# A change to a kernel

A Trainium2 kernel in raw Bass. Each change is traced through the code before it is run; then its result is given, and at the end why.

## The inputs

From the reference program:

~~~python
D_MODEL = 1024
BATCH = 1
SEQ = 256
DEPTH = 2
N_META = 16
EPS = 1e-6
SSD_D_INNER = 2 * D_MODEL
SSD_HEAD_DIM = 64
SSD_HEADS = SSD_D_INNER // SSD_HEAD_DIM
SSD_GROUPS = 8
SSD_HPG = SSD_HEADS // SSD_GROUPS
SSD_STATE = 128
SSD_CONV = 4
SSD_CHUNK = 128
SSD_CONV_DIM = SSD_D_INNER + 2 * SSD_GROUPS * SSD_STATE
SSD_IN_DIM = SSD_D_INNER + SSD_CONV_DIM + SSD_HEADS
MLA_HEADS = 16
MLA_NOPE = 64
MLA_ROPE = 32
MLA_V = 64
MLA_QK = MLA_NOPE + MLA_ROPE
MLA_Q_RANK = 384
MLA_KV_RANK = 256
MLA_IN_DIM = MLA_Q_RANK + MLA_KV_RANK + MLA_ROPE
ROPE_THETA = 10000.0
ATTN_BLOCK = 128
D_FF = 4 * D_MODEL
N_SSD_LAYERS = (DEPTH + 1) // 2
N_MLA_LAYERS = DEPTH // 2
N_MEM = 256
RMS_EPS = 1e-6
N_SUBNORMS = 6
ML_HEADS = 4
ML_QK_DIM = D_MODEL // 2 // ML_HEADS
ML_V_DIM = D_MODEL // ML_HEADS
ML_CHUNK = 64
ML_GATE_CAP = 15.0
ML_IN_WIDTH = 2 * ML_HEADS * ML_QK_DIM + 2 * D_MODEL + 2 * ML_HEADS
SB_HEADS = 16
SB_HEAD_DIM = D_MODEL // SB_HEADS
SB_BLOCK = 128
XA_HEADS = 4
def setup_inputs(seed=0):
    out = dict(first_inputs(seed))
    for name, value in second_inputs(seed + 1).items():
        if name != "x":
            out[name + "_2"] = value
    return out
def setup_inputs(seed=0):
    import zlib
    import numpy as np
    out = dict(_drawn_inputs(seed))
    spreads = {}
    factors = {'ssd_norm': 2.672,
     'mla_q_a_norm': 8.0,
     'mla_kv_a_norm': 8.0,
     'mla_q_norm': 8.0,
     'mla_k_norm': 8.0,
     'mem_norm_gain_2': 28.159,
     'ml_head_gain_2': 51.136,
     'norm_gains_2': 4.818}
    for name, (base, spread) in spreads.items():
        noise = np.random.default_rng([zlib.crc32(name.encode()), seed]).standard_normal(out[name].shape)
        drawn = base * np.exp(spread * noise) if base else spread * noise
        out[name] = __import__('jax').numpy.asarray(drawn.astype(out[name].dtype))
    for name, factor in factors.items():
        out[name] = (out[name] * factor).astype(out[name].dtype)
    return out
~~~

## The kernel

This version passes the check below. Parts that the changes do not touch are left out, as marked.

~~~python
from contextlib import ExitStack
import concourse.bass as bass
from concourse import mybir
ALU = mybir.AluOpType
ACT = mybir.ActivationFunctionType
AX = mybir.AxisListType
F32 = mybir.dt.float32
F32R = mybir.dt.float32r
T1 = 272
T2 = 256
NMETA = 16
TILES = [(0, 16), (16, 128), (144, 128)]
LATENT = (3, 4, 5, 0, 1, 2)
QUART = [(0, 6), (6, 6), (12, 5), (17, 5)]
LOGS = "natural_log_exp_and_others"
EXPS = "exp_and_others"
COLS = {}
# ... lines 18 to 32 stand in the diff
    "gate": 8, "mlin": 8, "mlo": 8, "sbqkv": 8, "sbo": 8,
    "xq0": 8, "xkv0": 8, "xo0": 8, "xq1": 8, "xkv1": 8, "xo1": 8, "gu0": 8, "gu1": 8,
    "fd0_6": 6, "fd0_5": 5, "fd1_6": 6, "fd1_5": 5,
}
NRAW = 4
NWS = 4
LEAD = 3
# ... lines 40 to 70 left out
AT = {b: i for i, b in enumerate(PLAN)}
# ... lines 72 to 92 left out
    def then_inc(self, sem, n):
        return self
class Queue:
    def __init__(self, eng):
        self.eng, self.seen, self.i, self.fed, self.tab, self.root = eng, {}, 0, 0, "", None
    def wait_ge(self, sem, n):
        if self.eng is None:
            return
        assert n >= 1, sem.name
        if self.seen.get(sem.name, 0) < n:
            self.seen[sem.name] = n
            self.eng.wait_ge(sem, n)
    def block(self, name, r, m):
        i = self.i
        assert PLAN[i] == (name, r, m), (PLAN[i], name, r, m)
        self.i += 1
        return i
    def matmul(self, o, l, r, start, stop, skip=False):
        return self.eng.matmul(o, l, r, start=start, stop=stop, skip_group_check=skip) if self.eng else Nothing()
    def transpose(self, o, i, ident):
        return self.eng.transpose(o, i, ident) if self.eng else Nothing()
    def activation(self, o, i, f, scale=1.0, bias=0.0, accum=None):
        if self.eng is None:
            return Nothing()
        if accum is None:
            return self.eng.activation(o, i, f, bias=bias, scale=scale)
        return self.eng.activation(o, i, f, bias=bias, scale=scale, accum_out=accum)
# ... lines 120 to 124 left out
    def tt(self, o, a, b, op):
        return self.eng.tensor_tensor(o, a, b, op) if self.eng else Nothing()
# ... lines 127 to 132 left out
    def stt(self, o, a, s, b, op0, op1):
        if self.eng is None:
            return Nothing()
        return self.eng.scalar_tensor_tensor(out=o, in0=a, scalar=s, in1=b, op0=op0, op1=op1)
    def copy(self, o, a):
        return self.eng.tensor_copy(o, a) if self.eng else Nothing()
# ... lines 139 to 142 left out
    def scan(self, o, a, b, v, op0, op1):
        return self.eng.tensor_tensor_scan(o, a, b, v, op0, op1) if self.eng else Nothing()
# ... lines 145 to 148 left out
def bc(ap, n):
    return ap.unsqueeze(1).broadcast_to([ap.shape[0], n, ap.shape[1]])
def bl(ap, n):
    return ap.unsqueeze(2).broadcast_to([ap.shape[0], ap.shape[1], n])
def build_program(nc, cpack, xin, memin, W, out):
    with ExitStack() as ctx:
        def sb(name, shape, dt=F32):
            return ctx.enter_context(nc.sbuf_tensor(name, shape, dt))
        def sem(name):
            return ctx.enter_context(nc.semaphore(name))
        sigs = []
        def sig(name):
            sigs.append(Sig(sem(name)))
            return sigs[-1]
        cp = sb("cp", [128, NCOL])
        def cc(name, i=0, w=None, p0=0, p1=128):
            a, full = COLS[name]
            return cp[p0:p1, a + i:a + i + (full - i if w is None else w)]
        X = sb("X", [128, 8, T1])
        HNH = sb("HNH", [128, 8, T1], F32R)
        HNL = sb("HNL", [128, 8, T1], F32R)
# ... lines 170 to 180 left out
        banks = [ctx.enter_context(nc.psum_tensor(f"pb{i}", [128, 512], F32)) for i in range(8)]
        SUMS = banks[7]
        RST, RPO, RR2, RKV, RG0, RG1 = range(6)
        def row(n, T):
            return Rbuf[:, n, 0:T]
        at = [0]
        def carve(*shape):
            n = 1
            for s in shape:
                n *= s
            a = SCR[:, at[0]:at[0] + n]
            at[0] += n
            assert at[0] <= 16128, at[0]
            if len(shape) == 2:
                return a.rearrange("p (a b) -> p a b", b=shape[1])
            if len(shape) == 3:
                return a.rearrange("p (a b c) -> p a b c", b=shape[1], c=shape[2])
            return a
# ... lines 199 to 203 left out
        hi, lo = sig("w_high"), sig("w_low")
        use = sig("block_done")
        evd, eva = sig("evicted_dve"), sig("evicted_act")
# ... lines 207 to 209 left out
        lnr, rough, nw, rms = sig("ln_of_sum"), sig("rms_rough"), sig("newton_step"), sig("rms_done")
        ah, al = sig("as_high"), sig("as_low")
        xpd, xpp = sig("x_added_dve"), sig("x_added_pool")
        def act_split(q, i):
            while q.fed < min(i + LEAD + 1, len(PLAN)):
                j = q.fed
                q.fed += 1
                n = KC[PLAN[j][0]] * 128
                q.wait_ge(s_raw[j % NRAW], 16 * (j // NRAW + 1))
                if j >= NWS:
                    q.wait_ge(*use[j - NWS])
                q.activation(WH[:, j % NWS, 0:n], RAW[:, j % NRAW, 0:n], ACT.Copy).then_inc(*hi(j))
        def dve_split(q, i):
            while q.fed < min(i + LEAD_LO + 1, len(PLAN)):
                j = q.fed
                q.fed += 1
                n = KC[PLAN[j][0]] * 128
                q.wait_ge(*hi[j])
                q.tt(WL[:, j % NWS, 0:n], RAW[:, j % NRAW, 0:n], WH[:, j % NWS, 0:n].bitcast(F32),
                     ALU.subtract).then_inc(*lo(j))
        def load(q, j):
            name, r, m = PLAN[j]
            if j >= NRAW:
                q.wait_ge(*lo[j - NRAW])
            q.dma(RAW[:, j % NRAW, 0:KC[name] * 128], W[name][r, m]).then_inc(s_raw[j % NRAW], 16)
        def bank_of(i):
            name, r, m = PLAN[i]
            if name == "wqb":
                return banks[m // 2 % 2]
# ... lines 239 to 245 stand in the diff
            if name == "wqb":
                if m > 3:
                    if m % 2 == 0:
                        q.wait_ge(*qsq[m // 2 - 2])
                else:
                    q.wait_ge(*eva[AT["wk", 0, 7]])
            elif name == "mlao" and m < 3:
                q.wait_ge(*qsq[7])
                q.wait_ge(*kw[15])
            elif name == "mlao" and m == 3:
                q.wait_ge(*ex[14])
            elif AT["ssd", 0, FIRST] <= i - 3 <= AT["ssd", 0, 47]:
                q.wait_ge(*ssd_read(i - 4))
            elif (name, m) in MEMBANK:
                for w in v_free(name, m):
                    q.wait_ge(*w)
            elif i > AT["mlin", 0, 23]:
                q.wait_ge(*evicted(max(j for j in range(i - 12, i) if bank_of(j) is bank_of(i))))
            elif i >= 3:
                q.wait_ge(*evicted(i - 3))
        def pe_block(q, name, r, m, T, xs):
            i = q.block(name, r, m)
            pe_bank_free(q, i)
            q.wait_ge(*lo[i])
            pe_chunks(q, i, T, xs, 0, KC[name])
        def pe_chunks(q, i, T, xs, k0, k1):
            o = bank_of(i)[:, 0:T]
            kc = KC[PLAN[i][0]]
            for k in range(k0, k1):
                xh, xl, ready = xs[k]
                wh = WH[:, i % NWS, k * 128:(k + 1) * 128]
                wl = WL[:, i % NWS, k * 128:(k + 1) * 128]
                q.wait_ge(*ready)
                q.matmul(o, wh, xh, k == 0, False)
                q.matmul(o, wh, xl, False, False)
                t = q.matmul(o, wl, xh, False, k == kc - 1)
                if k == kc - 1:
                    t.then_inc(*use(i))
        def act_block(q, name, r, m, T):
            i = q.block(name, r, m)
            act_split(q, i)
            return i, bank_of(i)[:, 0:T]
# ... lines 288 to 291 left out
        def hn_chunks(key):
            T = NORMS[key][3]
            return [(HNH[:, c, 0:T], HNL[:, c, 0:T], hn[key, c]) for c in range(8)]
        def as_chunks(tag, c0, n, T, by=1):
            return [(ASH[:, c0 + c, 0:T], ASL[:, c0 + c, 0:T], al[tag, c // by]) for c in range(n)]
        def pe_product(q, key, k, T, free):
# ... lines 298 to 307 left out
            if k == 0 and free:
                q.wait_ge(*free)
# ... lines 310 to 322 left out
        def pe_rest(q, key, T, free=None):
# ... lines 324 to 329 left out
        def pool_pair(q, key, c, T):
            if c % 2 and c < 6:
                q.wait_ge(*square[key, c])
                q.tt(SQ[:, c - 1, 0:T], SQ[:, c - 1, 0:T], SQ[:, c, 0:T], ALU.add).then_inc(*pair(key, c // 2))
        def pool_chain(q, key, c, T):
            if 0 < c < CHAINED[key]:
# ... lines 336 to 338 left out
                q.tt(SQ[:, 0, 0:T], SQ[:, 0, 0:T], SQ[:, c, 0:T], ALU.add).then_inc(*added(key, c))
# ... lines 340 to 342 left out
        def act_table(q, key, r, T, D, free=None, eps=None):
            q.table(LOGS)
            q.wait_ge(*summed[key])
            if free:
                q.wait_ge(*free)
# ... lines 348 to 350 left out
            q.activation(r, r, ACT.Exp, -0.5).then_inc(*rough(key))
        def dve_newton(q, key, r, ss, D, ready, eps=1e-6):
# ... lines 353 to 357 left out
            q.stt(w, ss, eps * D, r, ALU.add, ALU.mult).then_inc(*nw(key, 0))
            q.wait_ge(*nw[key, 0])
            q.stt(w, w, -0.5 / D, r, ALU.mult, ALU.mult).then_inc(*nw(key, 1))
            q.wait_ge(*nw[key, 1])
            q.stt(r, w, 1.5, r, ALU.add, ALU.mult).then_inc(*rms(key))
        def act_norm(q, key, c, ready, free, d=None):
# ... lines 364 to 366 left out
            if free:
                q.wait_ge(*free)
            q.activation(HNH[:, c, 0:T] if d is None else d, x, ACT.Copy, cc(gname, gi * 8 + c, 1)).then_inc(*high(key, c))
            act_square(q, key, c, x, T, ready)
        def dve_norm(q, key, c, h=None, d=None):
# ... lines 372 to 375 left out
            q.stt(d, X[:, c, t0:t0 + T], cc(gname, gi * 8 + c, 1), h.bitcast(F32), ALU.mult, ALU.subtract).then_inc(*hn(key, c))
        def act_part(q, tag, c, dst, src, free, *ready, scale=1.0):
            for w in ready:
                q.wait_ge(*w)
            if free:
                q.wait_ge(*free)
            q.activation(dst, src, ACT.Copy, scale).then_inc(*ah(tag, c))
        def dve_part(q, tag, c, dst, src, h):
            q.wait_ge(*ah[tag, c])
            q.tt(dst, src, h.bitcast(F32), ALU.subtract).then_inc(*al(tag, c))
# ... lines 386 to 410 left out
        ident, tap, tanh, silu = sig("conv_base"), sig("conv_tap"), sig("tanh"), sig("silu")
# ... lines 412 to 521 left out
        def pe_ssd(q):
# ... lines 523 to 528 left out
            xs = [(HNH[:, c, 0:T1], HNL[:, c, 0:T1], nl[c]) for c in range(8)]
# ... lines 530 to 537 left out
            ax = as_chunks("ssd", 0, 16, T1)
# ... lines 539 to 542 left out
            begun = []
# ... lines 544 to 913 left out
        def pe_mlp(q, l, nxt):
            key = f"mlp{l}"
            xs = hn_chunks(key)
# ... lines 917 to 1131 left out
        def pe_scores(q, p, e):
# ... lines 1133 to 1141 left out
            for n, (c0, w) in enumerate(SEGS):
                o = 256 * e + 128 * n
                qry = Qt[:, p % 2, o:o + 128]
# ... lines 1145 to 1194 left out
        def pe_mla(q):
            xs = hn_chunks("mla")
# ... lines 1197 to 1387 left out
        def dve_rope_keys(q, k):
# ... lines 1389 to 1405 left out
            elif k == 3:
                q.wait_ge(*kpe["twice"])
                q.wait_ge(*kpe["inverse"])
                q.stt(kpr[64:128, 1, :], kpr[64:128, 1, :], 1.0 / 256, w, ALU.mult, ALU.mult).then_inc(*kpe("scaled"))
        def dve_columns(q, key, c0, n):
            dve_newton(q, ("col", key), RC[:, c0:c0 + n], banks[5][:, c0:c0 + n], 1, rough["col", key])
        def dve_value(q, v):
# ... lines 1413 to 1416 left out
            if n == 0:
                q.wait_ge(*cleared["vmt"])
                q.stt(vmt[0:32, 4 * f:4 * f + 4, :], b[0:32, :].rearrange("p (a b) -> p a b", b=128), RC[0:32, 2:3],
                      bc(cc("bdm", 0, 128, 0, 32), 4), ALU.mult, ALU.mult).then_inc(*vev(v))
# ... lines 1421 to 1429 left out
        def dve_weigh_key(q, h):
            q.wait_ge(*kfill[h // 2])
            q.wait_ge(*bk[h])
            q.stt(Kt[:, h, :], Kt[:, h, :], cc("kn1"), banks[2][:, 0:T1], ALU.mult, ALU.mult).then_inc(*kw(h))
        def dve_root(q, p):
# ... lines 1435 to 1440 left out
            q.tt(r[:, 0:4].rearrange("p (e n) -> p e n", n=2),
                 banks[3][:, 500:504].rearrange("p (e n) -> p e n", n=2), bc(RC[:, 5:7], 2), ALU.mult).then_inc(*qss(p))
        def dve_root_end(q, p):
# ... lines 1444 to 1446 left out
            q.stt(r[:, 8:12].rearrange("p (e n) -> p e n", n=2), r[:, 4:8].rearrange("p (e n) -> p e n", n=2), SC,
                  bc(RC[:, 0:2], 2), ALU.mult, ALU.mult).then_inc(*rh(p))
# ... lines 1449 to 1466 left out
        def dve_mla(q):
            dve_norm(q, "mla", 7)
            R = row(RST, T1)
            for n, j in enumerate(LATENT):
# ... lines 1471 to 1483 left out
                if j < 5:
                    q.tt(ql[:, j, :], b, R, ALU.mult).then_inc(*evd(i))
                    dve_low_lat(q, j)
                else:
                    q.tt(kpr[64:128, 0, :], b[64:128, :], R[64:128, :], ALU.mult).then_inc(*evd(i))
            kv16 = row(RKV, T1)[0:16, :]
            for c in range(8):
                i, b = dve_block(q, "wk", 0, c, T1)
                q.wait_ge(*use[i])
                q.copy(Kt[0:64, 2 * c, :], b[0:64, :]).then_inc(*evd(i))
# ... lines 1494 to 1505 left out
            q.tt(RK[0:16, 1, :], RK[0:16, 1, :], banks[5][0:16, 16:16 + T1], ALU.add).then_inc(*rkd("ss"))
# ... lines 1507 to 1514 left out
            q.tt(RKP[32:48, :], RK[0:16, 1, :], RKP[0:16, :].bitcast(F32), ALU.subtract).then_inc(*rkd("low"))
# ... lines 1516 to 1546 left out
            for m in range(8):
# ... lines 1548 to 1550 left out
                q.tt(X[:, m, NMETA:T1], X[:, m, NMETA:T1], b, ALU.add).then_inc(*evd(i))
# ... lines 1552 to 1555 left out
        def pool_mla(q):
# ... lines 1557 to 1561 left out
            q.wait_ge(*evd[AT["wk", 0, 7]])
            for p in range(8):
                q.copy(Kt[64:128, 2 * p:2 * p + 2, :], bc(kpr[64:128, 1, :], 2)).then_inc(*kfill(p))
# ... lines 1565 to 1581 left out
        yadd, ylast = sig("y_added"), sig("y_complete")
        ynorm = sig("y_normed_post")
        memsc = sig("mem_rooted")
        POSTS = ["mlo", "xo0", "fd0", "sbo", "xo1", "fd1"]
        NEXT = {"mlo": "xa0", "xo0": "ffn0", "fd0": "sb", "sbo": "xa1", "xo1": "ffn1", "fd1": None}
        GAIN = {"mlo": 1, "xo0": 3, "fd0": 5, "sbo": 7, "xo1": 9, "fd1": 11}
# ... lines 1588 to 1594 stand in the diff
                "sbo": [("v", 1, 3)], "xo1": [], "fd1": []}
        WAVE = {"sbo": "xq1", "xo1": "gu1"}
        FIRSTS = {"mlo": 1, "xo0": 1, "fd0": 1, "sbo": 0, "xo1": 0, "fd1": 0}
        def x_added(post, m):
            return (xpp if m % 2 else xpd)[post, m]
        def x_before(post, m):
# ... lines 1601 to 1609 left out
        def mem_parts(l, kind, m):
            if l == 0:
                return as_chunks("mem0", 8, 8, T2)
            if kind == "k" and m < 5:
                return as_chunks("mem0", 8, 8, T2)
            if kind == "k" or m == 0:
                return as_chunks("mem2", 0, 8, T2)
            return as_chunks("mem1", 8, 8, T2)
# ... lines 1618 to 1628 stand in the diff
                    wh = WH[:, ids[j] % NWS, 256 * k:256 * k + 256]
                    wl = WL[:, ids[j] % NWS, 256 * k:256 * k + 256]
                    q.wait_ge(*ready)
                    q.matmul(o, xh[:, 128 * t:128 * t + 128], wh, j == 0 and k == 0, False)
                    q.matmul(o, xl[:, 128 * t:128 * t + 128], wh, False, False)
                    mm = q.matmul(o, xh[:, 128 * t:128 * t + 128], wl, False, j == 1 and k == 3)
            mm.then_inc(*use(ids[j]))
        def pe_fill(q, kind, l, m):
            xs = mem_parts(l, kind, m)
            if kind == "k":
                pe_block(q, f"xkv{l}", 0, m, T2, xs)
                return
            ids = v_blocks(q, l, m)
            for j in range(2):
                pe_v_rows(q, ids, xs, j)
# ... lines 1644 to 1648 left out
        def act_fill_end(q, kind, l, m):
            if kind == "k":
                i = AT[f"xkv{l}", 0, m]
                q.wait_ge(*use[i])
                if l:
                    q.wait_ge(*xs_[0, 3])
                q.activation(KM[:, m, :], bank_of(i)[:, 0:T2], ACT.Copy).then_inc(*eva(i))
                return
            i = AT[f"xkv{l}", 0, 8 + 2 * m]
            q.wait_ge(*use[i + 1])
            if l:
                q.wait_ge(*xov[0, m])
            for t in range(2):
                q.activation(VM[:, t, 256 * m:256 * m + 256], bank_of(i + t)[:, 0:256], ACT.Copy).then_inc(*eva(i + t))
        def act_fill(q, *f):
            act_fill_begin(q, *f)
            act_fill_end(q, *f)
        def dve_fill(q, kind, l, m):
            if kind == "k":
                dve_block(q, f"xkv{l}", 0, m, T2)
            else:
                dve_split(q, v_blocks(q, l, m)[1])
        def v_free(name, m):
            return {("xkv0", 8): [eb[3], dm[3]], ("xkv0", 9): [dm[3]], ("xkv0", 10): [hg[3]], ("xkv0", 11): [ab[3]],
# ... lines 1673 to 1684 stand in the diff
        def pe_post_norm(q, post, free):
            fill, nxt = FILL[post], NEXT[post]
            for f in fill[:FIRSTS[post]]:
                pe_fill(q, *f)
            pe_rest(q, post, T2, free)
            for f in fill[FIRSTS[post]:]:
                pe_fill(q, *f)
            if post == "xo1":
                pe_warm(q, 9)
            if post in WAVE:
                pe_wave(q, post)
                return
            for m in range(8 if nxt else 0):
                pe_feed(q, nxt, m, T2, rms[post])
# ... lines 1699 to 1701 left out
        def pe_wave(q, post):
            nxt = NEXT[post]
            xs = hn_chunks(nxt)
            ids = [q.block(WAVE[post], 0, m) for m in range(2)]
            for i in ids:
                pe_bank_free(q, i)
                q.wait_ge(*lo[i])
# ... lines 1709 to 1734 left out
        def dve_post(q, post):
            n = POSTS.index(post)
            for m in range(8):
# ... lines 1738 to 1743 left out
                q.copy(Y[:, m, :], b).then_inc(*evd(i))
        def dve_post_norm(q, post):
# ... lines 1746 to 1750 left out
            def add(m):
                if m % 2 == 0:
# ... lines 1753 to 1755 left out
                    q.tt(d, d, Y[:, m, :], ALU.add).then_inc(*xpd(post, m))
# ... lines 1757 to 1759 left out
            for m in range(8):
# ... lines 1761 to 1764 left out
                q.stt(Y[:, m, :], Y[:, m, :], cc("ng", gi * 8 + m, 1), r, ALU.mult, ALU.mult).then_inc(*ynorm(post, m))
# ... lines 1766 to 1771 left out
        def pool_post_norm(q, post):
            for m in (1, 3, 5, 7):
# ... lines 1774 to 1776 left out
                q.tt(d, d, Y[:, m, :], ALU.add).then_inc(*xpp(post, m))
        def dve_mem_root(q, c):
            q.wait_ge(*rms["mem"])
            q.stt(MR[:, c, :], MR[:, c, :], cc("memn", c, 1), RM[:, :], ALU.mult, ALU.mult).then_inc(*memsc(c))
        MEMPARTS = {"mem0": (8, lambda: use[AT["down1", 3, 7]]), "mem1": (8, lambda: use[AT["fd0_5", 1, 7]]),
                    "mem2": (0, lambda: use[AT["fd0_5", 0, 7]])}
        def act_mem(q, tag, c):
            c0, free = MEMPARTS[tag]
            act_part(q, tag, c, ASH[:, c0 + c, 0:T2], MR[:, c, :], free(), memsc[c])
        def dve_mem(q, tag, c):
            c0 = MEMPARTS[tag][0]
            dve_part(q, tag, c, ASL[:, c0 + c, 0:T2], MR[:, c, :], ASH[:, c0 + c, 0:T2])
        at[0] = base
        gt = carve(6, T2)
        KQ = carve(2, 2, T2)
# ... lines 1792 to 1807 left out
        def pe_gate_core(q, k):
            if k == 1:
                q.wait_ge(*rms["ml"])
                for t in range(2):
                    mm = q.transpose(banks[4][:, 128 * t:128 * t + 128], row(RST, T2)[:, 128 * t:128 * t + 128], cc("ident"))
                mm.then_inc(*rtp("ml"))
            elif k == 4:
                q.wait_ge(*gd["w"])
                q.transpose(banks[3][:, 0:4], gt[0:4, 2, 0:128], cc("ident", 0, 4, 0, 4))
                q.transpose(banks[3][:, 4:8], gt[0:4, 2, 128:256], cc("ident", 0, 4, 0, 4)).then_inc(*gp("w"))
        def pe_ml_core(q, h, k):
            s = h % 2
            E = E3[:, s, :]
            if k == 0:
# ... lines 1822 to 1826 left out
                else:
                    q.wait_ge(*gd["wk"])
                q.matmul(banks[3][:, 0:256], sel, gt[:, 4, :], True, True)
                q.matmul(banks[3][:, 256:512], sel, gt[:, 5, :], True, True).then_inc(*bb_(h))
                key, qry = KQ[:, s, 0, :], KQ[:, s, 1, :]
                q.wait_ge(*evd[AT["mlin", 0, 6 * h + 1]])
# ... lines 1833 to 1835 left out
                q.matmul(banks[4][:, 256:384], key[:, 128:256], qry[:, 128:256], True, True).then_inc(*scr(h))
            elif k == 2:
                bn, bd = banks[5], banks[6]
                q.wait_ge(*dm[h])
                q.wait_ge(*eva[AT["mlin", 0, 6 * h + 3]])
# ... lines 1841 to 1851 left out
                q.matmul(bd[:, 128:256], cc("ones"), E[:, 256:384], False, True, True).then_inc(*den(h))
            elif k == 3:
# ... lines 1854 to 1859 left out
                q.matmul(SUMS[:, 0:T2], cc("ones"), SQ[:, 4 + s, 0:T2], False, True).then_inc(*summed(key))
        def pe_mlstm(q):
            xs = hn_chunks("ml")
# ... lines 1863 to 1955 left out
        def dve_gate_core(q, k):
            g = [gt[0:4, i, :] for i in range(6)]
            one = cc("onerow", 0, 256, 0, 4)
# ... lines 1959 to 2017 left out
        def dve_mlstm(q):
            R = row(RST, T2)
# ... lines 2020 to 2123 left out
        def pe_cross(q, l):
            key = f"xa{l}"
            xs, ax = hn_chunks(key), as_chunks(key, 0, 8, T2, 2)
            begun = []
# ... lines 2128 to 2205 left out
        def dve_cross(q, l):
            key = f"xa{l}"
            R = row(RST, T2)
            dve_norm(q, key, 7)
            for m in range(8):
# ... lines 2211 to 2220 left out
                q.tt(QX[:, h % 2, k2, :], b, R, ALU.mult).then_inc(*evd(i))
# ... lines 2222 to 2249 left out
        def pe_ffn(q, l):
            key, post = f"ffn{l}", f"fd{l}"
            xs = hn_chunks(key)
# ... lines 2253 to 2298 left out
        def dve_ffn(q, l):
            key, post = f"ffn{l}", f"fd{l}"
            R = row(RST, T2)
# ... lines 2302 to 2304 left out
            for kind, q4 in ffn_order():
                c0, n = QUART[q4]
                if kind == "up":
                    for j in range(n):
# ... lines 2309 to 2317 left out
                        q.stt(v, b, 0.5, R, ALU.mult, ALU.mult).then_inc(*evd(i))
# ... lines 2319 to 2321 left out
                        q.stt(v, TMP[:, 3 + x % 2, 0:T2], 1.0, v, ALU.add, ALU.mult).then_inc(*gsil(l, x))
# ... lines 2323 to 2328 left out
                else:
                    for m in range(8):
                        i, b = dve_block(q, fd_name(l, q4), q4 % 2, m, T2)
                        q.wait_ge(*use[i])
                        if q4 == 0:
                            q.wait_ge(*x_added(f"xo{l}", m))
                            q.tt(Y[:, m, :], b, R, ALU.mult).then_inc(*evd(i))
                        else:
# ... lines 2337 to 2339 left out
                            q.tt(TMP[:, 6 + x % 2, 0:T2], b, R, ALU.mult).then_inc(*evd(i))
                        if q4 == 3 and m == 7:
                            q.wait_ge(*evd[i])
                            q.wait_ge(*yadd[l, 2, 7])
                            q.tt(Y[:, 7, :], Y[:, 7, :], TMP[:, 6 + x % 2, 0:T2], ALU.add).then_inc(*ylast(l))
                        if l == 0 and q4 == 3:
                            dve_mem(q, "mem2", m)
            dve_post_norm(q, post)
        def pool_ffn(q, l):
            post = f"fd{l}"
            for q4 in (1, 2, 3):
                for m in range(8 if q4 < 3 else 7):
                    x = 8 * q4 + m
                    q.wait_ge(*evd[AT[fd_name(l, q4), q4 % 2, m]])
                    if q4 > 1:
                        q.wait_ge(*yadd[l, q4 - 1, m])
                    q.tt(Y[:, m, :], Y[:, m, :], TMP[:, 6 + x % 2, 0:T2], ALU.add).then_inc(*yadd(l, q4, m))
                    if q4 == 3:
                        pool_pair(q, post, m, T2)
# ... lines 2359 to 2383 stand in the diff
                    if c:
# ... lines 2385 to 2519 stand in the diff
            q.dma(cp[:, 0:NFIRST], cpack[:, 0:NFIRST]).then_inc(s_cp[0], 16)
            for i in range(4):
                q.dma(X[:, 2 * i:2 * i + 2, :], xin[:, 2 * i:2 * i + 2, :]).then_inc(s_x[i], 16)
            for j in range(len(PLAN)):
                load(q, j)
                if j == 6:
                    q.dma(cp[:, NFIRST:], cpack[:, NFIRST:]).then_inc(s_cp[1], 16)
# ... lines 2527 to 2585 left out
        block = ctx.enter_context(nc.Block())
# ... lines 2587 to 2601 left out
def kernel(**inputs):
# ... lines 2603 to 2606 left out
    def lay(w, r, kc):
        m = w.shape[1] // 128
        return np.ascontiguousarray(
            w.reshape(r, kc, 128, m, 128).transpose(0, 3, 2, 1, 4)).reshape(r, m, 128, kc * 128)
# ... lines 2611 to 2614 left out
    arr = {}
# ... lines 2616 to 2627 left out
    wm = f["mla_w_in"][0]
# ... lines 2629 to 2635 left out
    arr["wv"] = np.ascontiguousarray(wkv[:, :, 64:128].reshape(1, 2, 128, 1024))
    arr["mlao"] = lay(f["mla_w_out"][0], 1, 8)
    ml = f["ml_w_in_2"][0]
    gw = np.zeros((1024, 128), np.float32)
    gw[:, 0:4] = ml[:, 3072:3076]
    gw[:, 32:36] = ml[:, 3076:3080]
    arr["gate"] = lay(gw, 1, 8)
    cols = []
    for h in range(4):
        cols += [ml[:, 512 + 128 * h:640 + 128 * h], ml[:, 128 * h:128 * h + 128],
                 ml[:, 1024 + 256 * h:1280 + 256 * h], ml[:, 2048 + 256 * h:2304 + 256 * h]]
    arr["mlin"] = lay(np.concatenate(cols, 1), 1, 8)
    for h in range(4):
# ... lines 2649 to 2656 stand in the diff
        kv = f["xa_w_kv_2"][l]
        vv = kv[:, 1024:2048].reshape(2, 4, 128, 4, 256).transpose(3, 0, 2, 1, 4).reshape(1, 8, 128, 1024)
        arr[f"xkv{l}"] = np.concatenate([lay(kv[:, 0:1024], 1, 8), vv], 1)
        arr[f"xo{l}"] = lay(f["xa_w_o_2"][l], 1, 8)
        gu = f["ffn_w_gate_up_2"][l].reshape(1024, 2, 22, 128).transpose(0, 2, 1, 3).reshape(1024, 5632)
        arr[f"gu{l}"] = lay(gu, 1, 8)
        fd = f["ffn_w_down_2"][l]
        arr[f"fd{l}_6"] = lay(fd[0:1536], 2, 6)
        arr[f"fd{l}_5"] = lay(fd[1536:2816], 2, 5)
    C = np.zeros((128, NCOL), np.float32)
    def put(name, a, i=0, p0=0):
        c = COLS[name][0] + i
        C[p0:p0 + a.shape[0], c:c + a.shape[1]] = a
    def colm(v):
        return v.reshape(-1, 128).T
    j = np.arange(128)
    put("eps", np.full((128, 1), 1e-6, np.float32))
    put("one", np.ones((128, 1), np.float32))
    put("ident", np.eye(128, dtype=np.float32))
# ... lines 2676 to 2689 stand in the diff
    sel[64:128, 15] = 1.0
    put("sel2", sel)
    bdm = np.zeros((128, 128), np.float32)
    bdm[0:16, 0:64] = 1.0
    bdm[16:32, 64:128] = 1.0
    put("bdm", bdm)
    rsel = np.zeros((128, 16), np.float32)
    rsel[0:16] = np.eye(16)
    rsel[32:48] = np.eye(16)
    put("rsel", rsel)
    put("i384", np.full((128, 1), 1.0 / 384, np.float32))
    put("i256", np.full((128, 1), 1.0 / 256, np.float32))
# ... lines 2702 to 2746 left out
~~~

## The check

Each version is built for the chip and then run in the instruction-level simulator with its race detector on. The run must end, and the outputs must be finite and agree with the reference within bounds. A version can fail by a data race, a semaphore race, a deadlock, NaN or inf, wrong values, a read of memory that it has not written, or a refusal by the build. The simulator fills memory that was never written with NaN and refuses most reads of bytes that still belong to an earlier tile.

## Change 1, to the kernel above

~~~diff
--- before.py
+++ after.py
@@ -18,15 +18,14 @@
 _at = 0
 for _n, _w in [("eps", 1), ("one", 1), ("lnmix", 16), ("ones", 128), ("ident", 128), ("tri", 128), ("convw", 128),
                ("convb", 32), ("dtb", 1), ("dsel", 32), ("alog", 1), ("ssdd", 16), ("ssdn", 16), ("lnmlp", 16),
-               ("ntge", 128), ("nones", 128),
-               ("m384", 384), ("s384", 384), ("n384", 384), ("cmask", 128), ("sel2", 142), ("bdm", 128),
+               ("m384", 384), ("again", 384), ("past", 128), ("cmask", 128), ("sel2", 142), ("bdm", 128),
                ("i384", 1), ("i256", 1), ("rsel", 16), ("cs", 272), ("onerow", 256),
                ("qan", 3), ("kvan", 2), ("qn", 1), ("kn", 1), ("kn1", 1), ("memn", 8), ("ng", 96), ("gatb", 1),
                ("hg", 8)]:
     COLS[_n] = (_at, _w)
     _at += _w
 NCOL = _at
-NFIRST = COLS["ntge"][0]
+NFIRST = COLS["m384"][0]
 KC = {
     "dt": 8, "ssd": 8, "ssdo": 8, "up0": 8, "down0": 8, "up1": 8, "down1": 8,
     "mlain": 8, "wqb": 3, "wk": 2, "wv": 8, "mlao": 8,
@@ -239,7 +238,8 @@
             return banks[3 if name == "mlao" and m == 3 else MEMBANK.get((name, m), i % 3)]
         def evicted(i):
             name, r, m = PLAN[i]
-            act = name in ("up0", "up1", "wk", "xkv0", "xkv1") or name == "mlin" and m % 6 in (2, 3)
+            act = name in ("up0", "up1", "wk", "xkv0", "xkv1") or name == "mlin" and m % 6 in (2, 3) or (
+                name == "sbqkv" and m % 6 in (4, 5))
             return (eva if act else evd)[i]
         def pe_bank_free(q, i):
             name, r, m = PLAN[i]
@@ -1588,7 +1588,7 @@
         HNFREE = {"xa0": ("mlin", 0, 23), "ffn0": ("xq0", 0, 7), "sb": ("gu0", 0, 43), "xa1": ("sbqkv", 0, 23),
                   "ffn1": ("xq1", 0, 7)}
         LAST = {"ml": ("down1", 3, 7), "xa0": ("mlin", 0, 23), "ffn0": ("xq0", 0, 7), "sb": ("fd0_5", 1, 7),
-                "xa1": ("sbqkv", 0, 23), "ffn1": ("xq1", 0, 7)}
+                "xa1": ("sbqkv", 0, 21), "ffn1": ("xq1", 0, 7)}
         FILL = {"mlo": [("k", 0, 6), ("k", 0, 7), ("v", 0, 0), ("v", 0, 1), ("v", 0, 2)],
                 "xo0": [("k", 1, m) for m in range(5)],
                 "fd0": [("k", 1, 5), ("k", 1, 6), ("k", 1, 7), ("v", 1, 0)],
@@ -1618,11 +1618,10 @@
         def v_blocks(q, l, h):
             return [q.block(f"xkv{l}", 0, 8 + 2 * h + j) for j in range(2)]
         def pe_v_rows(q, ids, xs, j):
-            if j == 0:
-                for i in ids:
-                    pe_bank_free(q, i)
-            q.wait_ge(*lo[ids[j]])
             for t in range(2):
+                if j == 0:
+                    pe_bank_free(q, ids[t])
+                q.wait_ge(*lo[ids[j]])
                 o = bank_of(ids[t])[:, 0:256]
                 for k in range(4):
                     xh, xl, ready = xs[4 * j + k]
@@ -1673,12 +1672,13 @@
                     ("xkv0", 12): [eva[AT["xkv0", 0, 8]]], ("xkv0", 13): [eva[AT["xkv0", 0, 9]]],
                     ("xkv1", 8): [xex[0, 3, 1]], ("xkv1", 9): [eva[AT["xkv0", 0, 13]]],
                     ("xkv1", 14): [zd[7, 0]], ("xkv1", 15): [zd[7, 1]]}[name, m]
-        def pe_post(q, post, ax, free, begun=()):
-            for i in begun:
-                pe_chunks(q, i, T2, ax, 4, 6)
+        def pe_post(q, post, ax, free, begun=(), done=4):
+            if done < 6:
+                for i in begun:
+                    pe_chunks(q, i, T2, ax, done, 6)
             for m in range(8):
                 if m < len(begun):
-                    pe_chunks(q, begun[m], T2, ax, 6, 8)
+                    pe_chunks(q, begun[m], T2, ax, max(done, 6), 8)
                 else:
                     pe_block(q, post, 0, m, T2, ax)
                 pe_feed(q, post, m, T2, free)
@@ -2359,25 +2359,27 @@
             pool_post_norm(q, post)
         at[0] = base
         QK = carve(2, 2, T2)
-        vT3 = carve(2, T2)
-        vtk3 = carve(2, 2, 128)
+        VT = carve(4, 2, 256)
         Ls = carve(2, 2, 384)
         Ws = carve(2, 2, 384)
-        vtt, vtd = sig("sb_v_transposed"), sig("sb_v_copied")
-        zq, zs, zd = sig("z_ps"), sig("z_suffix_ps"), sig("z_masked")
-        la, lx_, ll, lsp, lm = sig("l_abs"), sig("l_exp"), sig("l_ln"), sig("l_softplus"), sig("l_masked")
-        wex, sbo = sig("w_exp"), sig("sb_out_ps")
+        WT = carve(2, 2, 384)
+        RT2 = carve(2)
+        rts, rtd = sig("sb_root_turned"), sig("sb_root_on_rows")
+        zq, zd = sig("z_ps"), sig("log_w")
+        la, lx_, ll, lsp, cum = sig("l_abs"), sig("l_exp"), sig("l_ln"), sig("l_softplus"), sig("l_summed")
+        wex, wm, wt, wcp = sig("w_exp"), sig("w_masked"), sig("w_turned"), sig("w_copied")
+        sbo = sig("sb_out_ps")
+        TURNED = (5, 7)
         def sb_cores(n):
-            return [(c, n - 3 * c - 3) for c in range(8) if n - 3 * c - 3 in (0, 2, 3)]
+            return [(c, n - 3 * c - 3) for c in range(8) if 0 <= n - 3 * c - 3 <= 6]
+        def sb_query(c):
+            return AT["sbqkv", 0, 6 * (c // 2) + 2 * (c % 2)]
+        def sb_values(c):
+            return AT["sbqkv", 0, 6 * (c // 2) + 4]
         def pe_sb_core(q, c, k):
             s = c % 2
             if k == 0:
-                q.wait_ge(*evd[AT["sbqkv", 0, 3 * c + 2]])
-                if c:
-                    q.wait_ge(*vtd[c - 1])
-                for i in range(2):
-                    t = q.transpose(banks[5][:, 128 * i:128 * i + 128], vT3[:, s, 128 * i:128 * i + 128], cc("ident"))
-                t.then_inc(*vtt(c))
+                q.wait_ge(*evd[sb_query(c) + 1])
                 for e in range(2):
                     z = banks[3 + e]
                     qry, key = QK[64 * e:64 * e + 64, s, 0, :], QK[64 * e:64 * e + 64, s, 1, :]
@@ -2385,135 +2387,182 @@
                         q.wait_ge(*zd[c - 1, e])
                     else:
                         q.wait_ge(*eva[AT["xkv1", 0, 8 + e]])
-                    q.matmul(z[:, 0:256], key[:, 0:128], qry, True, False, True)
-                    q.matmul(z[:, 256:384], key[:, 128:256], qry[:, 128:256], False, False, True).then_inc(*zq(c, e))
-            elif k == 2:
+                    q.matmul(z[:, 0:256], qry[:, 128:256], key, True, False, True)
+                    q.matmul(z[:, 256:384], qry[:, 0:128], key[:, 0:128], False, True, True).then_inc(*zq(c, e))
+            elif k == 4:
                 for e in range(2):
-                    z, L = banks[3 + e], Ls[:, s, e, :]
-                    q.wait_ge(*lm[c, e])
-                    q.matmul(z[:, 0:256], cc("ntge"), L[:, 0:256], False, False, True)
-                    q.matmul(z[:, 256:384], cc("ntge"), L[:, 256:384], False, True, True)
-                    q.matmul(z[:, 128:256], cc("nones"), L[:, 256:384], False, True, True).then_inc(*zs(c, e))
-            else:
+                    b, w = banks[TURNED[e]], Ws[:, s, e, :]
+                    q.wait_ge(*wm[c, e])
+                    if c:
+                        q.wait_ge(*wcp[c - 1, e])
+                    else:
+                        q.wait_ge(*rtd["sb"])
+                    q.transpose(b[:, 0:128], w[:, 256:384], cc("ident"))
+                    q.transpose(b[:, 128:256], w[:, 0:128], cc("ident"))
+                    q.transpose(b[:, 256:384], w[:, 128:256], cc("ident")).then_inc(*wt(c, e))
+            elif k == 5:
                 if c:
                     q.wait_ge(*al["sb", c - 1])
-                q.wait_ge(*vtd[c])
+                q.wait_ge(*eva[sb_values(c) + 1])
                 for e in range(2):
                     o = banks[6][64 * e:64 * e + 64, :]
-                    w = Ws[:, s, e, :]
-                    q.wait_ge(*wex[c, e])
-                    q.matmul(o[:, 0:256], vtk3[:, s, 0, 64 * e:64 * e + 64], w[:, 0:256], True, False, True)
-                    q.matmul(o[:, 128:256], vtk3[:, s, 1, 64 * e:64 * e + 64], w[:, 256:384], False, True,
+                    v = 128 * (c % 2) + 64 * e
+                    w = WT[:, s, e, :]
+                    q.wait_ge(*wcp[c, e])
+                    q.matmul(o[:, 0:256], VT[:, c // 2, 0, v:v + 64], w[:, 0:256], True, False, True)
+                    q.matmul(o[:, 128:256], VT[:, c // 2, 1, v:v + 64], w[:, 256:384], False, True,
                              True).then_inc(*sbo(c, e))
         def pe_sb(q):
-            xs = hn_chunks("sb")
+            xs, ax = hn_chunks("sb"), as_chunks("sb", 0, 8, T2)
             for n in range(24):
-                pe_block(q, "sbqkv", 0, n, T2, xs)
+                j = n % 6
+                if j > 3:
+                    i = AT["sbqkv", 0, n - j + 4]
+                    q.block("sbqkv", 0, n)
+                    pe_v_rows(q, (i, i + 1), xs, j - 4)
+                else:
+                    pe_block(q, "sbqkv", 0, n, T2, xs)
                 if n == 0:
                     pe_rest(q, "sb", T2)
+                if n == 2:
+                    q.wait_ge(*rms["sb"])
+                    for t in range(2):
+                        mm = q.transpose(banks[5][:, 128 * t:128 * t + 128], row(RST, T2)[:, 128 * t:128 * t + 128],
+                                         cc("ident"))
+                    mm.then_inc(*rts(0))
                 for c, k in sb_cores(n):
                     pe_sb_core(q, c, k)
-            for n in range(24, 28):
-                if n in (24, 26):
-                    pe_fill(q, "v", 1, n // 2 - 11)
+            begun = []
+            for n in range(24, 31):
+                if n < 28:
+                    j = n % 2
+                    if j == 0:
+                        ids = v_blocks(q, 1, n // 2 - 11)
+                    pe_v_rows(q, ids, mem_parts(1, "v", n // 2 - 11), j)
+                else:
+                    i = q.block("sbo", 0, n - 28)
+                    pe_bank_free(q, i)
+                    q.wait_ge(*lo[i])
+                    pe_chunks(q, i, T2, ax, 0, 7)
+                    begun.append(i)
                 for c, k in sb_cores(n):
                     pe_sb_core(q, c, k)
-            pe_post(q, "sbo", as_chunks("sb", 0, 8, T2), rms["sb"])
-            pe_post_norm(q, "sbo", rms["sb"])
+            pe_post(q, "sbo", ax, wcp[7, 1], begun, 7)
+            pe_post_norm(q, "sbo", wcp[7, 1])
         def act_sb_core(q, c, k):
             s = c % 2
-            if k == 0:
+            if k < 2:
+                e = k
+                L, z = Ls[:, s, e, :], banks[3 + e][:, 0:384]
+                q.wait_ge(*zq[c, e])
+                if c > 1:
+                    q.wait_ge(*zd[c - 2, e])
+                q.activation(L, z, ACT.Abs).then_inc(*la(c, e))
+                q.wait_ge(*la[c, e])
+                q.activation(L, L, ACT.Exp, -1.0).then_inc(*lx_(c, e))
+                q.wait_ge(*lx_[c, e])
+                q.activation(L, L, ACT.Ln, 1.0, cc("one")).then_inc(*ll(c, e))
+            elif k < 4:
+                e = k - 2
+                w = Ws[:, s, e, :]
+                q.wait_ge(*zd[c, e])
+                q.activation(w, w, ACT.Exp).then_inc(*wex(c, e))
+            elif k == 4:
                 for e in range(2):
-                    L, z = Ls[:, s, e, :], banks[3 + e][:, 0:384]
-                    q.wait_ge(*zq[c, e])
+                    q.wait_ge(*wt[c, e])
                     if c > 1:
-                        q.wait_ge(*zs[c - 2, e])
-                    q.activation(L, z, ACT.Abs).then_inc(*la(c, e))
-                    q.wait_ge(*la[c, e])
-                    q.activation(L, L, ACT.Exp, -1.0).then_inc(*lx_(c, e))
-                    q.wait_ge(*lx_[c, e])
-                    q.activation(L, L, ACT.Ln, 1.0, cc("one")).then_inc(*ll(c, e))
-            elif k == 2:
-                for e in range(2):
-                    w = Ws[:, s, e, :]
-                    q.wait_ge(*zd[c, e])
-                    q.activation(w, w, ACT.Exp).then_inc(*wex(c, e))
-            else:
+                        q.wait_ge(*sbo[c - 2, e])
+                    q.activation(WT[:, s, e, :], banks[TURNED[e]][:, 0:384], ACT.Copy).then_inc(*wcp(c, e))
+            elif k == 6:
                 act_part(q, "sb", c, ASH[:, c, 0:T2], banks[6][:, 0:T2], use[AT["fd0_5", 0, 7]], sbo[c, 1])
         def act_sb(q):
             q.table(LOGS)
             for n in range(24):
-                act_block(q, "sbqkv", 0, n, T2)
+                i, b = act_block(q, "sbqkv", 0, n, T2)
                 if n == 0:
                     act_table(q, "sb", row(RST, T2), T2, 1024, evd[AT[LAST["sb"]]])
                 for c, k in sb_cores(n):
                     act_sb_core(q, c, k)
-                if 12 <= n < 20:
-                    act_mem(q, "mem1", n - 12)
-            for n in range(24, 28):
-                if n in (24, 26):
-                    act_fill(q, "v", 1, n // 2 - 11)
+                if n % 3 == 2:
+                    act_mem(q, "mem1", n // 3)
+                if n % 6 == 5:
+                    q.wait_ge(*rtd["sb"])
+                    q.wait_ge(*use[i])
+                    for t in range(2):
+                        q.activation(VT[:, n // 6, t, :], bank_of(i - 1 + t)[:, 0:256], ACT.Copy,
+                                     RT2[:, t:t + 1]).then_inc(*eva(i - 1 + t))
+            for n in range(24, 31):
+                if n < 28:
+                    if n % 2 == 0:
+                        ids = v_blocks(q, 1, n // 2 - 11)
+                    act_split(q, ids[n % 2])
+                else:
+                    act_split(q, AT["sbo", 0, n - 28])
                 for c, k in sb_cores(n):
                     act_sb_core(q, c, k)
+                if n in (25, 27):
+                    act_fill_end(q, "v", 1, n // 2 - 11)
             act_post(q, "sbo")
             act_post_norm(q, "sbo")
         def dve_sb_core(q, c, k):
             s = c % 2
-            if k == 0:
-                q.wait_ge(*vtt[c])
+            if k in (1, 2):
+                e = k - 1
+                L, z = Ls[:, s, e, :], banks[3 + e][:, 0:384]
+                q.wait_ge(*ll[c, e])
+                q.stt(L, z, 0.0, L, ALU.max, ALU.add).then_inc(*lsp(c, e))
+                q.wait_ge(*lsp[c, e])
+                q.scan(L[:, ::-1], cc("again"), L[:, ::-1], 0.0, ALU.mult, ALU.add).then_inc(*cum(c, e))
+                q.wait_ge(*cum[c, e])
                 if c > 1:
-                    q.wait_ge(*sbo[c - 2, 1])
-                q.copy(vtk3[:, s, :, :], banks[5][:, 0:256].rearrange("p (i d) -> p i d", i=2)).then_inc(*vtd(c))
-                for e in range(2):
-                    L = Ls[:, s, e, :]
-                    q.wait_ge(*ll[c, e])
-                    q.stt(L, banks[3 + e][:, 0:384], 0.0, L, ALU.max, ALU.add).then_inc(*lsp(c, e))
-            elif k == 2:
-                for e in range(2):
-                    q.wait_ge(*zs[c, e])
-                    if c > 1:
-                        q.wait_ge(*sbo[c - 2, e])
-                    q.tt(Ws[:, s, e, :], banks[3 + e][:, 0:384], cc("n384"), ALU.add).then_inc(*zd(c, e))
-            else:
+                    q.wait_ge(*wt[c - 2, e])
+                q.tt(Ws[:, s, e, :], z, L, ALU.subtract).then_inc(*zd(c, e))
+            elif k == 6:
                 dve_part(q, "sb", c, ASL[:, c, 0:T2], banks[6][:, 0:T2], ASH[:, c, 0:T2])
         def dve_sb(q):
             R = row(RST, T2)
             dve_norm(q, "sb", 7)
             for n in range(24):
-                c, j = divmod(n, 3)
-                s = c % 2
+                p, j = divmod(n, 6)
                 i, b = dve_block(q, "sbqkv", 0, n, T2)
                 if n == 0:
                     dve_newton(q, "sb", R, SUMS[:, 0:T2], 1024, rough["sb"])
                     q.wait_ge(*rms["sb"])
-                q.wait_ge(*use[i])
-                if c > 1:
-                    q.wait_ge(*(zq[c - 2, 1] if j < 2 else vtt[c - 2]))
-                if j == 0:
-                    q.stt(QK[:, s, 0, :], b, 0.125, R, ALU.mult, ALU.mult).then_inc(*evd(i))
-                elif j == 1:
-                    q.tt(QK[:, s, 1, :], b, R, ALU.mult).then_inc(*evd(i))
-                else:
-                    q.tt(vT3[:, s, :], b, R, ALU.mult).then_inc(*evd(i))
                 for x, k in sb_cores(n):
                     dve_sb_core(q, x, k)
-                if 12 <= n < 20:
-                    dve_mem(q, "mem1", n - 12)
-            for n in range(24, 28):
-                if n in (24, 26):
-                    dve_fill(q, "v", 1, n // 2 - 11)
-                for c, k in sb_cores(n):
-                    dve_sb_core(q, c, k)
+                if j < 4:
+                    c = 2 * p + j // 2
+                    q.wait_ge(*use[i])
+                    if c > 1:
+                        q.wait_ge(*zq[c - 2, 1])
+                    if j % 2 == 0:
+                        q.stt(QK[:, c % 2, 0, :], b, 0.125, R, ALU.mult, ALU.mult).then_inc(*evd(i))
+                    else:
+                        q.tt(QK[:, c % 2, 1, :], b, R, ALU.mult).then_inc(*evd(i))
+                if n == 2:
+                    q.wait_ge(*rts[0])
+                    q.copy(RT2[:, :], banks[5][:, 0:256].rearrange("p (t c) -> p t c", t=2)[:, :, 0]).then_inc(*rtd("sb"))
+                if n and n % 3 == 0:
+                    dve_mem(q, "mem1", n // 3 - 1)
+            for n in range(24, 31):
+                if n < 28:
+                    if n % 2 == 0:
+                        ids = v_blocks(q, 1, n // 2 - 11)
+                    dve_split(q, ids[n % 2])
+                else:
+                    dve_split(q, AT["sbo", 0, n - 28])
+                for x, k in sb_cores(n):
+                    dve_sb_core(q, x, k)
+                if n == 24:
+                    dve_mem(q, "mem1", 7)
             dve_post(q, "sbo")
             dve_post_norm(q, "sbo")
         def pool_sb(q):
-            for n in range(28):
-                for c, k in sb_cores(n):
-                    if k == 0:
-                        for e in range(2):
-                            L = Ls[:, c % 2, e, :]
-                            q.wait_ge(*lsp[c, e])
-                            q.tt(L, L, cc("s384"), ALU.mult).then_inc(*lm(c, e))
+            for c in range(8):
+                for e in range(2):
+                    w = Ws[:, c % 2, e, 128:384].rearrange("p (a k) -> p a k", k=128)
+                    q.wait_ge(*wex[c, e])
+                    q.tt(w, w, bc(cc("past"), 2), ALU.mult).then_inc(*wm(c, e))
             pool_post(q, "sbo")
             pool_post_norm(q, "sbo")
         def sync_program(q):
@@ -2649,8 +2698,11 @@
         v = ml[:, 1024 + 256 * h:1280 + 256 * h]
         arr["mlin"][0, 6 * h + 2:6 * h + 4] = v.reshape(2, 4, 128, 256).transpose(0, 2, 1, 3).reshape(2, 128, 1024)
     arr["mlo"] = lay(f["ml_w_out_2"][0], 1, 8)
-    sw = f["sb_w_qkv_2"][0].reshape(1024, 3, 8, 128).transpose(0, 2, 1, 3).reshape(1024, 3072)
-    arr["sbqkv"] = lay(sw, 1, 8)
+    sw = f["sb_w_qkv_2"][0].reshape(1024, 3, 4, 256)
+    arr["sbqkv"] = lay(np.concatenate([sw[:, w, p, 128 * e:128 * e + 128]
+                                       for p in range(4) for w, e in ((0, 0), (1, 0), (0, 1), (1, 1), (2, 0), (2, 1))], 1), 1, 8)
+    for p in range(4):
+        arr["sbqkv"][0, 6 * p + 4:6 * p + 6] = sw[:, 2, p].reshape(2, 4, 128, 256).transpose(0, 2, 1, 3).reshape(2, 128, 1024)
     arr["sbo"] = lay(f["sb_w_out_2"][0], 1, 8)
     for l in range(2):
         arr[f"xq{l}"] = lay(f["xa_w_q_2"][l], 1, 8)
@@ -2676,14 +2728,14 @@
     le = (j[:, None] <= j[None, :]).astype(np.float32)
     lt = (j[:, None] < j[None, :]).astype(np.float32)
     put("tri", le)
-    put("ntge", -(j[:, None] >= j[None, :]).astype(np.float32))
-    put("nones", -np.ones((128, 128), np.float32))
     put("ones", np.ones((128, 128), np.float32))
     one = np.ones((128, 128), np.float32)
     put("m384", np.concatenate([le, one, le], 1))
-    put("s384", np.concatenate([lt, one, lt], 1))
-    neg = np.where(lt > 0, 0.0, -1e30).astype(np.float32)
-    put("n384", np.concatenate([neg, 0 * one, neg], 1))
+    again = one - np.eye(128, k=-1, dtype=np.float32)
+    turn = one.copy()
+    turn[0, 127] = 0.0
+    put("again", np.concatenate([turn, again, again], 1)[:, ::-1])
+    put("past", lt.T)
     put("cmask", np.where(j[None, :] <= j[:, None], 0.0, -1e30).astype(np.float32))
     sel = np.zeros((128, 142), np.float32)
     sel[0:64, 14] = 1.0
~~~

### Trace

1. The hunks in order.
   - Constants: `ntge`, `nones`, `s384`, `n384` leave; `again` (384) and `past` (128) come; `NFIRST` is now `COLS["m384"][0]`.
   - `evicted`: `sbqkv` blocks with m%6 in (4, 5) count on `eva`.
   - `LAST["xa1"]` becomes `("sbqkv", 0, 21)`.
   - `pe_v_rows`: bank waits move inside the `t` loop.
   - `pe_post`: a `done` argument sets where the begun blocks resume.
   - Stick-breaking section: query rows in z (banks 3, 4), a DVE scan, transposes through banks 5 and 7, `VT` evicted by ACT, `WT`, `RT2`, new semaphores, seven stages per core, and loops to n = 30 with three `sbo` blocks begun early.
   - Host: `sbqkv` reordered, values laid as rows; `again` and `past` packed.

2. Is the new z layout consistent? `z[:, 0:256]` takes stationary `qry[:,128:256]` and moving `key`, so it holds query tile 1 against 256 keys. `z[:, 256:384]` holds query tile 0 against keys 0..127. The first matmul starts, clearing the bank's written bits; the second has no start and hits columns whose bits are clear, so it overwrites. That agrees with the Trainium skill's PSUM page on `first_mm`.

3. Do scan and mask give the right weights? The scan walks L from 383 down, and the factor for position x is `concat([turn, again, again])[x]`. `again` is zero at column r-1 of row r, so the sum restarts at the last strictly past key. Row 0 of tile 1 has no such key in columns 128..255; `turn[0,127] = 0` restarts it at 127. Rows r > 0 restart inside 128..255 and carry on into 0..127. The result is z minus the softplus sum from the key to the restart, at most 0 up to rounding, so Exp stays finite. Pool multiplies columns 128..383 by `past` (k < q), and columns 0..127 are all past. The values are right.

4. Are the transposes placed correctly? `w[:,256:384]` goes to `b[:,0:128]` (keys tile 0, queries tile 0), `w[:,0:128]` to `b[:,128:256]`, and `w[:,128:256]` to `b[:,256:384]`. The output matmuls use `w[:,0:256]` with key tile 0 and `w[:,256:384]` with key tile 1 into `o[:,128:256]`. The shapes fit.

5. Bank 7 is `SUMS`. Core 0 waits on `rtd["sb"]`, which DVE raises after PE's `rts`, itself after `rms["sb"]`, hence after the Newton reads. Reuse by the post norm takes `wcp[7, 1]` as its free wait, the last ACT read of bank 7. Bank 5 at c = 0 is covered by `rtd` too. Later turns wait on `wcp[c - 1, e]`.

6. Operands: `q.tt(Ws..., z, L, ALU.subtract)` has one PSUM input, and so has the `stt`. Pool touches only SBUF. `RT2[:, t:t+1]` is a per-partition scale, and it is written before `rtd`, which ACT awaits before using it. `base` is set in left-out lines, so the carve total cannot be formed.

7. Value blocks: at n = 4 PE opens banks of blocks 4 and 5, waiting for the evictions of blocks 1 and 2. At n = 5 it closes both groups. ACT waits `use[i]` at the end of trip 5 and evicts with `eva(i-1)`, `eva(i)`. PE's block 7 then waits `eva[4]` and block 8 waits `eva[5]`. No cycle arises here. The host's `reshape(2, 4, 128, 256)` layout matches `256 * k` slicing.

8. The tail, core 7. `sb_cores(n)` gives k = n - 24 for c = 7: k = 4 at n = 28, k = 5 at n = 29, k = 6 at n = 30. On ACT, k = 5 does nothing, and k = 6 is `act_part(q, "sb", 7, ...)`, raising `ah["sb", 7]`. DVE's `dve_part` then raises `al["sb", 7]`.

9. PE in the tail. Let S be the plan index of `sbo` 0. At n = 28, 29, 30 PE takes S, S+1, S+2, which are consecutive because `q.block` advances by one and asserts the plan. Each runs `pe_chunks(q, i, T2, ax, 0, 7)`, that is k = 0..6. `kc` is 8, and `use(i)` is raised only `if k == kc - 1`, that is at k = 7. So after n = 30 none of `use[S]`, `use[S+1]`, `use[S+2]` has been raised. They come in `pe_post`, through `pe_chunks(q, begun[m], T2, ax, max(done, 6), 8)` with done = 7, and that first waits on `xs[7]`'s ready, `al["sb", 7]`.

10. Does ACT need one of these `use` values before it delivers `ah["sb", 7]`? `act_split(q, i)` feeds j up to i + LEAD = i + 3, and for each `q.wait_ge(*use[j - NWS])` with NWS = 4.
    - n = 28, i = S: j reaches S+3, waiting `use[S-1]`, the last value-fill block, finished by PE at n = 27. It passes.
    - n = 29, i = S+1: j reaches S+4, waiting `use[S]`. S+4 is `sbo` 4 of eight, so it is inside `PLAN`, and no earlier trip fed it.
    - n = 30 would ask for `use[S+1]` as well.
    The split stands before the core loop in the trip, and ACT's stream is in order, so `act_part` for core 7 at n = 30 lies behind the n = 29 wait.

11. The cycle is closed: ACT at n = 29 waits `use[S]`; PE raises it only after `al["sb", 7]`; DVE raises that only after `ah["sb", 7]`; ACT issues that at n = 30. Could the count be met by another increment? `use` is raised once per block in PE order, and the next increment after block S-1 is block S's own. Could PE arrive early? Chunk 7 reads `ASH`/`ASL` part 7, which is core 7's output, so no. The wait itself is genuine, since slot (S+4) % 4 equals S % 4 and WH of block S is still needed for its chunk 7.

12. Remaining places, briefly. `pe_post` for other posts keeps done = 4 and resumes at 4 and 6 as before. `zd[7, e]` still marks the last reader of banks 3 and 4 for `xkv1` 14 and 15. `LAST["xa1"]` moves to block 21, the last one DVE evicts through `evd`, consistent with the new `evicted`.

13. Weighing: arithmetic, masks and bank handovers hold in the printed lines. The four-slot weight ring with a lead of three cannot run past a block held unfinished while ACT still owes the last attention part. The cycle does not depend on timing, so the forecast is a hang near n = 29 of the stick-breaking tail, with no earlier fault found.

Verdict before the run: it deadlocks (chance of passing: 4 in 100).

### Result

The version deadlocked.

~~~text
DeadlockException: Deadlock detected!
simulate(): machine quiescent with 27 timeline(s) still parked — deadlock:
  core 0 I-12776: parked on SemWait { wait: SyncWait { sync_type: semaphore, id: 128, ant_name: Some("as_low"), wait_mode: sem_ge_imm, wait_value: Some(157), wait_reg: None }, receive_overhead_ns: 29 }
  core 0 I-18377: parked on SemWait { wait: SyncWait { sync_type: semaphore, id: 114, ant_name: Some("block_done"), wait_mode: sem_ge_imm, wait_value: Some(413), wait_reg: None }, receive_overhead_ns: 8 }
  core 0 I-22436: parked on SemWait { wait: SyncWait { sync_type: semaphore, id: 112, ant_name: Some("w_high"), wait_mode: sem_ge_imm, wait_value: Some(417), wait_reg: None }, receive_overhead_ns: 7 }
[cut]
~~~

## Trying a fix

Steps 9 to 11 found this. The parked waits fit: PE on `as_low` 157, likely core 7; ACT on `block_done` 413, likely `use[S]`; DVE on `w_high` 417, likely `hi[S+4]`. The message is cut. The repair must stop both splits at S+3 until core 7 is delivered.

~~~diff
--- before.py
+++ after.py
@@ -2498,5 +2498,5 @@
                     act_split(q, ids[n % 2])
                 else:
-                    act_split(q, AT["sbo", 0, n - 28])
+                    act_split(q, AT["sbo", 0, 0])
                 for c, k in sb_cores(n):
                     act_sb_core(q, c, k)
@@ -2551,5 +2551,5 @@
                     dve_split(q, ids[n % 2])
                 else:
-                    dve_split(q, AT["sbo", 0, n - 28])
+                    dve_split(q, AT["sbo", 0, 0] + LEAD - LEAD_LO)
                 for x, k in sb_cores(n):
                     dve_sb_core(q, x, k)
~~~

Both engines now stop at S+3, whose slot was freed by `use[S-1]`, and PE still gets low parts S to S+2. ACT and DVE reach core 7 at n = 30, PE finishes chunk 7, and `act_post` can then feed S+4, presumably through `act_block`. No storage is added. The remaining risk is a value error or race hidden by the hang, or a wait in the left-out post lines; the traced orders make a pass likely. Chance of passing: 86 in 100.

The patched version passed the check.

The run confirms that the queues no longer close the cycle; it was not a chip run. The patch cures the fault, and three blocks still begin early. It drops no split that could have run, since S+4 needs `use[S]`. "must stop both splits at S+3" is too strict: S+3 is the furthest that either split may reach before core 7 is delivered, and both could stop at S+2, the last block that PE takes by n = 30. Neither hunk was tested alone.

## Why change 1 failed

The deciding rule comes from the code: in a four-slot ring with in-order streams, no prefetch may wait on a block's slot ahead of work which that block's last chunk needs. Before the change PE ran each `sbo` block whole in `pe_post`, and on ACT and DVE core 7's last part, at n = 27, stood ahead of `act_post` and `dve_post`. A chip would hang too (not run), since each engine there also runs its own instruction stream and these waits can never be met.

The trace in hindsight. The forecast was right, and steps 9 to 11 decided it.

Of the two splits' waits the trace named only ACT's; DVE's wait on `hi[S+4]`, which the second hunk keeps behind core 7's last part, was not followed. `LEAD_LO` is not printed, but the patched version's `+ LEAD - LEAD_LO` cancels it, so DVE stops at S+3 whatever its value. Step 6 left the carve total open; the build settles it, and the patch alters no carve. The pass also supports the mask and scan readings of steps 2 to 4. No second fault showed.

To carry over. When blocks are begun early and left short of their last chunk, list every slot release they hold back. Then check that no queue waits on one of those releases, directly or through another queue, ahead of the work that the last chunk needs.
